# A change to a kernel

A Trainium2 kernel in Tile for eight cores. Each change is traced through the code before it is run; then its result is given, and at the end why.

## The inputs

From the reference program:

~~~python
D_MODEL = 2048
BATCH = 1
SEQ = 512
DEPTH = 1
PLE_DIM = 256
SG_HEADS = 4
SG_HEAD_DIM = 128
SG_WIDTH = SG_HEADS * SG_HEAD_DIM
SG_CHUNK = 128
SC_GROUPS = 4
SC_GROUP_DIM = 128
SC_WIDTH = SC_GROUPS * SC_GROUP_DIM
SC_KERNEL = 3
GDN_HEADS = 8
GDN_HEAD_DIM = 128
GDN_WIDTH = GDN_HEADS * GDN_HEAD_DIM
GDN_CONV = 4
GDN_CHUNK = 64
MIX_WIDTH = SG_WIDTH + SC_WIDTH + GDN_WIDTH
D_FF = 4 * D_MODEL
EPS = 1e-6
IN_SIZES = (2 * SG_WIDTH, 3 * SC_WIDTH, 3 * GDN_WIDTH, GDN_WIDTH, GDN_HEADS, GDN_HEADS)
IN_COLS = int(sum(IN_SIZES))
IN_SPLITS = [int(s) for s in np.cumsum(IN_SIZES)[:-1]]
kernel_name = "hybrid_sgu_shortconv_gdn_block"
_first_inputs = setup_float32
_narrow_inputs = setup_float32
~~~

The reference program's inputs, by name, type and shape, before any split over the cores:

~~~text
x: bfloat16 [1, 512, 2048]
p: bfloat16 [1, 1, 512, 256]
norm_mix: bfloat16 [1, 2048]
w_in: bfloat16 [1, 2048, 6672]
sg_ln_g: bfloat16 [1, 512]
sg_ln_b: bfloat16 [1, 512]
sg_w: bfloat16 [1, 4, 128, 128]
sg_b: bfloat16 [1, 4, 128]
sc_conv: bfloat16 [1, 3, 512]
gdn_conv: bfloat16 [1, 4, 3072]
gdn_a_log: bfloat16 [1, 8]
gdn_dt_bias: bfloat16 [1, 8]
gdn_norm: bfloat16 [1, 128]
out_norm_a: bfloat16 [1, 512]
out_norm_b: bfloat16 [1, 512]
w_o: bfloat16 [1, 2048, 2048]
norm_ffn: bfloat16 [1, 2048]
w_ff1: bfloat16 [1, 2048, 8192]
w_ff2: bfloat16 [1, 8192, 2048]
norm_ple: bfloat16 [1, 2048]
w_ple_gate: bfloat16 [1, 2048, 2048]
w_ple_proj: bfloat16 [1, 256, 2048]
norm_final: bfloat16 [2048]
~~~

## The kernel

This version passes the check below. Parts that the changes do not touch are left out, as marked.

~~~python
import math
from collections import deque
import numpy as np
import ml_dtypes
from concourse import mybir, bass
BF = mybir.dt.bfloat16
F32 = mybir.dt.float32
OP = mybir.AluOpType
AF = mybir.ActivationFunctionType
G8 = [list(range(8))]
ALL = ("core_a", "core_b", "hbm")
PAIR = ("core_a", "core_b")
EPS = 1e-6
def input_shard_spec():
    return {
        "p": (None, None, ALL, None),
        "sg_ln_g": (None, PAIR),
        "sg_ln_b": (None, PAIR),
        "sg_w": (None, PAIR, None, None),
        "sg_b": (None, PAIR, None),
        "sc_conv": (None, None, PAIR),
        "gdn_a_log": (None, ALL),
        "gdn_dt_bias": (None, ALL),
        "out_norm_a": (None, PAIR),
        "out_norm_b": (None, PAIR),
        "w_o": (None, None, ALL),
        "norm_ffn": (None, ALL),
        "w_ff1": (None, None, ALL),
        "w_ff2": (None, ALL, None),
    }
R_SC, R_GN, R_OA, R_OB, R_SB, R_NF, R_PLE, R_B = 0, 3, 4, 5, 6, 7, 9, 25
def constants():
    i = np.arange(128)
    I, J = i[:, None], i[None, :]
    c = {}
    c["ident"] = (I == J).astype(np.float32)
    c["ident2"] = c["ident"]
    for s in range(7):
        c["m%d" % s] = ((I >> (s + 1) == J >> (s + 1)) & ((I >> s) & 1 == 1) & ((J >> s) & 1 == 0)).astype(np.float32)
    c["tril"] = (J <= I).astype(np.float32)
    c["triu"] = (I <= J).astype(np.float32)
    c["pair"] = (I % 64 == J % 64).astype(np.float32)
    c["up"] = np.where(J > I, 1e30, 0).astype(np.float32)
    names = list(c)
    return names, np.stack([c[n] for n in names], 1).astype(ml_dtypes.bfloat16)
def kernel(tc, ins, outs):
    nc = tc.nc
    out = outs[0]
    PE, DV, AC, PO, SP = nc.tensor, nc.vector, nc.scalar, nc.gpsimd, nc.sync
    pid = SP.partition_id()
    pidv = DV.partition_id()
    pidp = PO.partition_id()
    pida = AC.partition_id()
    with tc.sbuf_pool(name="big", bufs=1) as big, tc.sbuf_pool(name="sb", bufs=1) as sb, tc.psum_pool(name="ps", bufs=1) as pp:
        BANKS = {"A": (0, 2), "B": (2, 4), "C": (6, 2)}
        def bank(name, tag, dt=F32):
            first, n = BANKS[tag]
            return pp.tile([128, 512 if dt == F32 else 1024], dt, name=name, tag=tag, bufs=n, offset=first * 2048)
        def one_bank(name, i):
            return pp.tile([128, 512], F32, name=name, offset=i * 2048)
        def st(shape, dt, name, **kw):
            return sb.tile(shape, dt, name=name, **kw)
        def at(off, shape, name, dt=BF, **kw):
            return big.tile(shape, dt, name=name, offset=off, **kw)
        def after(waiter, earlier):
            tc.add_manual_dep(waiter.ins, earlier.ins.name, mybir.DependencyInfo(mybir.DependencyClass.Sync, mybir.DependencyReason.DATA), reason="paced load")
        onesb = st([128, 128], BF, "onesb")
        DV.memset(onesb[:], 1.0)
        onec = st([128, 1], F32, "onec")
        DV.memset(onec[:], 1.0)
# ... lines 71 to 79 left out
        def keep_busy(n):
            for _ in range(n):
                PE.matmul(dumb[:], lhsT=dum[:, 0:128], rhs=dum[:], start=True, stop=True)
        with tc.manual_schedule(engines={mybir.EngineType.PE, mybir.EngineType.Activation, mybir.EngineType.DVE, mybir.EngineType.Pool}):
# ... lines 84 to 95 left out
            C = {n: cbt[:, j - 2, :] for j, n in enumerate(cn) if j >= 2}
# ... lines 97 to 99 left out
            def wload(off, col, n, name, dyn):
                t = at(off, [128, 16, n], name)
                SP.dma_start(out=t[:], in_=wbig[:, :, bass.ds(col + dyn * n, n)])
                return t
            w_ab = st([128, 16, 16], BF, "w_ab")
            SP.dma_start(out=w_ab[:], in_=wbig[:, :, 6656:6672])
            wk = at(32896, [128, 16, 128], "wk")
            for hf in range(2):
                SP.dma_start(out=wk[:, hf * 8:hf * 8 + 8, :], in_=wbig[:, hf * 8:hf * 8 + 8, bass.ds(3584 + pid * 128, 128)])
            SP.dma_start(out=cbt[:], in_=cbd[:, 2:, :])
            SP.dma_start(out=prmG[:], in_=ins["gdn_conv"][0].rearrange("j (s h c) -> j s h c", s=3, h=8)[:, :, bass.ds(pid, 1), :].rearrange("j s o c -> j s (o c)"))
            wv = wload(32896 + 8192, 4608, 128, "wv", pid)
            wq = wload(32896 + 4096, 2560, 128, "wq", pid)
# ... lines 113 to 115 left out
            for j in range(2):
                SP.dma_start(out=wsg[:, :, j, :], in_=wbig[:, :, bass.ds(512 * j + hp * 128, 128)])
            wsc = at(65792, [128, 16, 3, 128], "wsc")
            for j in (1, 2, 0):
                SP.dma_start(out=wsc[:, :, j, :], in_=wbig[:, :, bass.ds(1024 + 512 * j + hp * 128, 128)])
            xown = st([128, 4, 256], BF, "xown")
            SP.dma_start(out=xown[:], in_=ins["x"][0].rearrange("(t p) c -> p t c", p=128)[:, :, bass.ds(pid * 256, 256)])
            wo = at(78080, [128, 16, 256], "wo")
            SP.dma_start(out=wo[:], in_=ins["w_o"][0].rearrange("(k p) c -> p k c", p=128))
            wf1 = [at(86272 + 8192 * i, [128, 16, 256], "wf1_%d" % i) for i in range(4)]
            def load_ff1(i):
                return SP.dma_start(out=wf1[i][:], in_=ins["w_ff1"][0].rearrange("(k p) c -> p k c", p=128)[:, :, i * 256:(i + 1) * 256])
            load_ff1(0)
            load_ff1(1)
            nfb = st([128, 2, 512], BF, "nfb")
            for hf in range(2):
                SP.dma_start(out=nfb[hf * 64:hf * 64 + 64, :, :], in_=ins["norm_final"][:].rearrange("(b h c) -> h b c", b=2, h=2)[hf].partition_broadcast(64))
            dtb = st([128, 2], BF, "dtb")
            PO.dma_start(out=dtb[:, 0:1], in_=ins["gdn_dt_bias"][:, :].partition_broadcast(128).rearrange("p a b -> p (a b)"))
            PO.dma_start(out=dtb[:, 1:2], in_=ins["gdn_a_log"][:, :].partition_broadcast(128).rearrange("p a b -> p (a b)"))
            prmB = st([R_B, 128], BF, "prmB")
            PO.dma_start(out=prmB[R_SC:R_SC + 3, :], in_=ins["sc_conv"][0])
            PO.dma_start(out=prmB[R_GN:R_GN + 1, :], in_=ins["gdn_norm"][:, :])
            PO.dma_start(out=prmB[R_OA:R_OA + 1, :], in_=ins["out_norm_a"][:, :])
            PO.dma_start(out=prmB[R_OB:R_OB + 1, :], in_=ins["out_norm_b"][:, :])
            PO.dma_start(out=prmB[R_SB:R_SB + 1, :], in_=ins["sg_b"][0])
            PO.dma_start(out=prmB[R_NF:R_NF + 2, :], in_=ins["norm_ffn"][0].rearrange("(r c) -> r c", c=128))
            PO.dma_start(out=prmB[R_PLE:R_PLE + 16, :], in_=ins["norm_ple"][0].rearrange("(r c) -> r c", c=128))
            ones32 = st([128, 128], F32, "ones32")
            DV.memset(ones32[:], 1.0)
# ... lines 146 to 149 left out
            eal = st([128, 1], F32, "eal")
            AC.activation(out=eal[:], in_=dtb[:, 1:2], func=AF.Exp)
            def rsq(o, i):
                PO.tensor_tensor(out=o, in0=i, in1=mhalf[:, 0:o.shape[-1]], op=OP.pow)
            def param_cols(prm, n, name, tag="A"):
                b = bank(name + "b", tag, BF)
                PE.transpose(b[:, 0:n], prm[:], ident[0:n, 0:n])
                t = st([128, n], F32, name)
                DV.tensor_copy(out=t[:], in_=b[:, 0:n])
                return t
            pcA = param_cols(prmA, 16, "pcA")
            sqx = at(139520, [128, 16, 512], "sqx")
# ... lines 162 to 164 left out
            for i in range(4):
                for j in range(4):
                    k = 4 * i + j
                    src = xT[i][:, j, :]
                    if j == 1 or j == 3:
                        AC.activation(out=sqx[:, k, :], in_=src, func=AF.Square)
                    else:
                        (DV if j == 0 else PO).tensor_tensor(out=sqx[:, k, :], in0=src, in1=src, op=OP.mult)
                    DV.tensor_scalar(out=xnT[:, k, 2:514], in0=src, scalar1=pcA[:, k:k + 1], scalar2=None, op0=OP.mult)
                for j in (0, 1, 3, 2):
                    for t in range(4):
                        PE.matmul(ssb[:, t:t + 1], lhsT=sqx[:, 4 * i + j, t * 128:(t + 1) * 128], rhs=onesb[:, 0:1], start=False, stop=(i == 3 and j == 2 and t == 3))
                keep_busy(4 if i < 3 else 1)
            ab = bank("ab", "C")
            def ab_mm(i):
                for k in range(16):
                    PE.matmul(ab[:, i * 16:i * 16 + 16], lhsT=xnT[:, k, 2 + i * 128:2 + i * 128 + 128], rhs=w_ab[:, k, :], start=(k == 0), stop=(k == 15))
            for i in range(4):
                ab_mm(i)
            sst = st([128, 4], F32, "sst")
            DV.tensor_scalar(out=sst[:], in0=ssb[:, 0:4], scalar1=1.0 / 2048, scalar2=EPS, op0=OP.mult, op1=OP.add)
            rx = st([128, 4], F32, "rx")
            rsq(rx[:], sst[:])
            sgw_raw = st([128, 128], BF, "sgw_raw")
            PO.dma_start(out=sgw_raw[:], in_=ins["sg_w"][0, 0])
            lnb = st([128, 2, 128], BF, "lnb")
            PO.dma_start(out=lnb[:, 0, :], in_=ins["sg_ln_g"][:, :].partition_broadcast(128).rearrange("p a b -> p (a b)"))
            PO.dma_start(out=lnb[:, 1, :], in_=ins["sg_ln_b"][:, :].partition_broadcast(128).rearrange("p a b -> p (a b)"))
            pt = st([64, 256], BF, "pt")
            PO.dma_start(out=pt[:], in_=ins["p"][0, 0])
            xh = at(57472, [128, 16, 258], "xh")
            tha = (pida % 2) * 256
            th_ = (pidp % 2) * 256
            def xh_copy(q):
                AC.copy(out=xh[:, q * 4:q * 4 + 4, :], in_=xnT[:, q * 4:q * 4 + 4, bass.ds(tha, 258)])
            xh_copy(0)
            xh_copy(1)
            def rows_diag(r, n):
                dd = at(147712, [128, 4, 128], "rsd", tag="rsd", bufs=2)
                for c in range(n):
                    DV.tensor_scalar(out=dd[:, c, :], in0=ident, scalar1=r[:, c:c + 1], scalar2=None, op0=OP.mult)
                return dd
            def rows_mm(dd, n, name, tag):
                w = bank(name + "rw", tag)
                for c in range(n):
                    PE.matmul(w[:, c * 128:(c + 1) * 128], lhsT=onesb[:], rhs=dd[:, c, :], start=True, stop=True)
                return w
            def sum_cols(sq, n, name, tag):
                b = bank(name + "ss", tag)
                for c in range(n):
                    PE.matmul(b[:, c:c + 1], lhsT=sq[:, c * 128:(c + 1) * 128], rhs=onesb[:, 0:1], start=True, stop=True)
                return b[:, 0:n]
            dgc = st([128, 15, 128], BF, "dgc")
            rdx = rows_diag(rx, 4)
            abv = ab[:, 0:64].rearrange("p (i c) -> p i c", c=16)
            av = st([128, 4], F32, "av")
            bv = st([128, 4], F32, "bv")
            DV.tensor_tensor(out=av[:].unsqueeze(2), in0=abv[:, :, bass.ds(pidv, 1)], in1=rx[:].unsqueeze(2), op=OP.mult)
            DV.tensor_scalar(out=av[:], in0=av[:], scalar1=dtb[:, 0:1], scalar2=None, op0=OP.add)
            na = st([128, 4], F32, "na")
# ... lines 225 to 244 left out
            def need(key):
                while key not in V:
                    fill(0.01 - owed[0])
            def later(cost, f):
                todo.append((cost, f))
            V = {}
            def mm_job(name, n_mm, cost, mm, tag="A"):
                def step(i):
                    def f():
                        if i == 0:
                            V[name] = bank(name, tag)
                        mm(V[name], i)
                    return f
                return [(cost, step(i)) for i in range(n_mm)]
            def proj_job(w, name):
                return mm_job(name, 16, 0.263, lambda b, k: PE.matmul(b[:], lhsT=w[:, k, :], rhs=xnT[:, k, 2:514], start=(k == 0), stop=(k == 15)))
            def silu2(y, name):
                th = at(143616, [128, 512], "th", tag="th", bufs=2)
                AC.activation(out=th[:], in_=y, func=AF.Tanh, scale=0.5)
                o = st([128, 512], BF, name)
                DV.scalar_tensor_tensor(out=o[:], in0=th[:], scalar=1.0, in1=y, op0=OP.add, op1=OP.mult)
                return o
            def pre_(name):
                pre = st([128, 515], BF, "pre", tag="pre", bufs=2)
                DV.memset(pre[:, 0:3], 0.0)
                DV.tensor_tensor(out=pre[:, 3:515], in0=V[name + "p"][:], in1=rrow[:, 2:514], op=OP.mult)
                V[name + "pre"] = pre
            def cv_(s, name):
                pre = V[name + "pre"]
                cv = bank(name + "cv", "A")
                for j in range(4):
                    PE.matmul(cv[:], lhsT=dgc[:, 4 * s + j, :], rhs=pre[:, j:j + 512], start=(j == 0), stop=(j == 3))
                V[name + "2"] = silu2(cv[:], name + "2")
            def sq_(name):
                sq = at(145664, [128, 512], "sq", tag="sq", bufs=2)
                AC.activation(out=sq[:], in_=V[name + "2"][:], func=AF.Square)
                V[name + "sq"] = sq
            def tok(src, name, tag):
                b = bank(name, tag, BF)
                for c in range(4):
                    PE.transpose(b[:, c * 128:(c + 1) * 128], src[:, c * 128:(c + 1) * 128], ident)
                return b[:, 0:512].rearrange("p (c d) -> p c d", c=4)
            def bc(col):
                return col.unsqueeze(2).broadcast_to([128, 4, 128])
            CH = [slice(c * 128, (c + 1) * 128) for c in range(4)]
# ... lines 290 to 299 left out
            def vt_():
                vt = tok(V["v2"], "vt", "C")
                DV.tensor_tensor(out=vk[:, :, 0:128], in0=vt, in1=bc(V["hbr"][:]), op=OP.mult)
                V["vt"] = vt
            def q_ss():
                b = sum_cols(V["qsq"][:], 4, "q", "C")
                bq = st([128, 4], F32, "bq")
                DV.tensor_scalar(out=bq[:], in0=b, scalar1=4 * EPS, scalar2=128 * EPS, op0=OP.add, op1=OP.mult)
                V["bq"] = bq
# ... lines 309 to 323 left out
            def uv_mm(b, i):
                n, k = i // 16, i % 16
                PE.matmul(b[:, n * 256:(n + 1) * 256], lhsT=xh[:, k, 2 + n * 128:2 + n * 128 + 128], rhs=wsg[:, k, :, :].rearrange("p a b -> p (a b)"), start=(k == 0), stop=(k == 15))
# ... lines 327 to 348 left out
                    PO.tensor_scalar(out=dgc[:, 12 + j, :], in0=ident, scalar1=V["pcB"][:, R_SC + j:R_SC + j + 1], scalar2=None, op0=OP.mult)
# ... lines 350 to 360 left out
                DV.tensor_scalar(out=zg[:], in0=z2[:], scalar1=V["pcB"][:, R_GN:R_GN + 1], scalar2=0.5, op0=OP.mult, op1=OP.mult)
# ... lines 362 to 392 left out
            def sc_mm(j):
                lo, n = (2, 256) if j == 0 else (0, 258)
                return mm_job("scp%d" % j, 16, 0.134, lambda b, k: PE.matmul(b[:, 0:n], lhsT=wsc[:, k, j, :], rhs=xh[:, k, lo:258], start=(k == 0), stop=(k == 15)))
# ... lines 396 to 410 left out
                    DV.scalar_tensor_tensor(out=ya[:], in0=fb[:, n * 128:(n + 1) * 128], scalar=V["pcB"][:, R_SB:R_SB + 1], in1=V["g2"][:, n, 0, :], op0=OP.add, op1=OP.mult)
# ... lines 412 to 425 left out
            def yat_():
                b = bank("yaT", "C")
                for n in range(2):
                    PE.matmul(b[:, n * 128:(n + 1) * 128], lhsT=V["ya"][n][:], rhs=V["da"][n][:], start=True, stop=True)
                AC.activation(out=ysg[:], in_=b[:, 0:256], func=AF.Copy, scale=V["pcB"][:, R_OA:R_OA + 1])
            def sc1_():
                gcs_ = st([128, 258], BF, "gcs")
                DV.tensor_tensor(out=gcs_[:], in0=V["scp1"][:, 0:258], in1=V["rh2"][:], op=OP.mult)
                V["gcs"] = gcs_
            def sc2_():
                gm = st([128, 258], BF, "gm")
                DV.tensor_tensor(out=gm[:], in0=V["scp2"][:, 0:258], in1=V["gcs"][:], op=OP.mult)
                V["gm"] = gm
# ... lines 439 to 464 left out
            def y_out():
                w = rows_mm(V["ydd"], 2, "y", "C")
                DV.scalar_tensor_tensor(out=ysc[:], in0=V["yb"][:], scalar=V["pcB"][:, R_OB:R_OB + 1], in1=w[:, 0:256], op0=OP.mult, op1=OP.mult)
# ... lines 468 to 526 left out
            UT = [None, None]
            def mask(e, s):
                e.tensor_tensor(out=nM[s][:], in0=negA[:], in1=C["m%d" % s].unsqueeze(1).broadcast_to([128, 4, 128]), op=OP.mult)
# ... lines 530 to 548 left out
            def scal_a():
                DV.tensor_tensor(out=gd[:], in0=gcol[:, 4:8], in1=gcol[:, 0:4], op=OP.subtract)
                AC.activation(out=egc[:, 0:8], in_=gcol[:], func=AF.Exp)
                AC.activation(out=egc[:, 8:12], in_=gd[:], func=AF.Exp)
                AC.activation(out=erow[:], in_=grow[:], func=AF.Exp)
            def scal_b():
                DV.tensor_tensor(out=bex[:], in0=beta[:], in1=egc[:, 0:4], op=OP.mult)
                DV.tensor_tensor(out=bex[:], in0=bex[:], in1=kr2[:], op=OP.mult)
                DV.scalar_tensor_tensor(out=hbr[:], in0=beta[:], scalar=0.5, in1=kr[:], op0=OP.mult, op1=OP.mult)
                V["hbr"] = hbr
            def kt_():
                V["kt"] = tok(k2_, "kt", "C")
            def kbe_():
                DV.tensor_tensor(out=vk[:, :, 128:256], in0=V["kt"], in1=bc(bex[:]), op=OP.mult)
            def ktail_():
                DV.tensor_tensor(out=ktail[:], in0=V["kt"], in1=bc(egc[:, 8:12]), op=OP.mult)
            extra = deque([scal_a, scal_b, kt_, kbe_, ktail_])
            Ws = [None, None]
            def half(name, i):
                return pp.tile([128, 512], F32, name=name, tag="inv%d" % i, bufs=1, offset=(2 + i) * 2048)
# ... lines 569 to 601 left out
            U = [UT[c // 2][:, 0, (c % 2) * 128:(c % 2) * 128 + 128] for c in range(4)]
# ... lines 603 to 619 left out
            xc = ex.__enter__()
            def send(j, src):
                xc.remote_dma_broadcast_einops(yA[j][:], src[:], remote_sem=xc.sems[j], repeat="R p f -> S p R f")
                order.append(j)
            S = [None] * 4
# ... lines 625 to 630 left out
            def s_first(c):
                sb_[c] = bank("sb%d" % c, "B")
                PE.matmul(sb_[c][:, 0:128], lhsT=ktail[:, c, :], rhs=sol[:, c, 0:128], start=True, stop=(c == 0))
# ... lines 634 to 642 left out
            def v_part(c):
                vb = bank("vn%d" % c, "B")
                PE.matmul(vb[:, 0:128], lhsT=nkcdT[:, CH[c]], rhs=S[c][:], start=True, stop=True)
                DV.tensor_tensor(out=vnew[:, c, :], in0=vb[:, 0:128], in1=sol[:, c, 0:128], op=OP.add)
            def mn_part(c):
                b = bank("mn%d" % c, "B")
                PE.matmul(b[:, 0:128], lhsT=sol[:, c, 128:256], rhs=ktail[:, c, :], start=True, stop=True)
                AC.activation(out=mn[:, CH[c]], in_=b[:, 0:128], func=AF.Copy, scale=-1.0)
# ... lines 651 to 672 left out
            def o_norm_c(h):
                w = rows_mm(V["odd%d" % h], 2, "o%d" % h, "B")
                yc[h] = st([128, 256], BF, "yc%d" % h)
                DV.tensor_tensor(out=yc[h][:], in0=w[:, 0:256], in1=V["og%d" % h][:], op=OP.mult)
# ... lines 677 to 708 left out
            for j in order:
                xc.wait_inc(xc.sems[j], 16, acquire=[yA[j][:]])
            ex.__exit__(None, None, None)
            pcB = V["pcB"]
            hg = at(135424, [128, 2, 512], "hg")
            hr = at(137472, [128, 8, 2, 64], "hr")
            h2 = [bank("h2_%d" % c, "C") for c in range(2)]
            CT = [slice(0, 128), slice(128, 256)]
            for ct in range(2):
                PE.matmul(h2[ct][:], lhsT=rrow[:, 0:1].broadcast_to([128, 128]), rhs=wo[:, 0:2, :], start=True, stop=False)
                for i in range(4):
                    PE.matmul(h2[ct][:, CH[i]], lhsT=xown[:, i, CT[ct]], rhs=ident, start=False, stop=False)
            def wo_part(j, ct, last):
                if j < 2:
                    for k in range(8):
                        PE.matmul(h2[ct][:, j * 256:j * 256 + 256], lhsT=wo[:, 8 + k, CT[ct]], rhs=yA[j][:, k, :], start=False, stop=(last and k == 7))
                else:
                    for k in range(4):
                        PE.matmul(h2[ct][:], lhsT=wo[:, 4 * (j - 2) + k, CT[ct]], rhs=yA[j][:, 2 * k:2 * k + 2, :], start=False, stop=(last and k == 3))
            for j in order[:3]:
                for ct in range(2):
                    wo_part(j, ct, False)
            hA = [at(119040 + 8192 * c, [128, 8, 512], "hA%d" % c) for c in range(2)]
            hT = st([128, 16, 64], BF, "hT")
            with tc.collective(replica_groups=G8, shared_outs=[hA[0][:], hA[1][:], hT[:]], sems=3) as cc:
                for ct in range(2):
                    wo_part(order[3], ct, True)
                    AC.activation(out=hg[:, ct, :], in_=h2[ct][:], func=AF.Copy, scale=pcB[:, R_NF + ct:R_NF + ct + 1])
                    cc.remote_dma_broadcast_einops(hA[ct][:], hg[:, ct, :], remote_sem=cc.sems[ct], repeat="R p f -> S p R f")
                    DV.tensor_copy(out=hr[:, :, ct, :], in_=h2[ct][:].rearrange("p (s t) -> p s t", s=8))
                cc.remote_dma_broadcast_einops(hT[:].rearrange("p (r a) f -> p r a f", a=2), hr[:], remote_sem=cc.sems[2], rearrange="R p S a f -> S p R a f")
                for ct in range(2):
                    cc.wait_inc(cc.sems[ct], 16, acquire=[hA[ct][:]])
                cc.wait_inc(cc.sems[2], 16, acquire=[hT[:]])
            hid = at(135424, [128, 8, 512], "hid")
            def ff1_part(b, m, ct):
                first = None
                for r in range(8):
                    i_ = PE.matmul(b[:], lhsT=wf1[m // 2][:, 2 * r + ct, (m % 2) * 128:(m % 2) * 128 + 128], rhs=hA[ct][:, r, :], start=(ct == 0 and r == 0), stop=(ct == 1 and r == 7))
                    first = first or i_
                return first
            def ff1_end(b, m):
                r = st([128, 512], BF, "rl1", tag="rl1", bufs=2)
                AC.activation(out=r[:], in_=b[:], func=AF.Relu)
                DV.tensor_tensor(out=hid[:, m, :], in0=r[:], in1=r[:], op=OP.mult)
            wf2 = [at(4096 * k, [128, 2048], "wf2_%d" % k) for k in range(8)]
            wg = [at((32896 if k < 8 else 86272) + 4096 * (k % 8), [128, 2048], "wg%d" % k) for k in range(16)]
            wp = at(65792, [128, 2, 2048], "wp")
            def load_gate(k):
                after(SP.dma_start(out=wg[k][:], in_=ins["w_ple_gate"][0, k * 128:(k + 1) * 128, :]), firsts[0])
            fb1 = [one_bank("f1_%d" % m, m) for m in range(4)]
            firsts = [ff1_part(fb1[m], m, 0) for m in range(4)]
            after(load_ff1(2), firsts[0])
            after(load_ff1(3), firsts[0])
            for k in range(8):
                after(SP.dma_start(out=wf2[k][:], in_=ins["w_ff2"][0, k * 128:(k + 1) * 128, :]), firsts[0])
            after(SP.dma_start(out=wp[:], in_=ins["w_ple_proj"][0].rearrange("(k p) c -> p k c", p=128)), firsts[0])
            for k in range(8):
                load_gate(k)
            for m in range(4):
                ff1_part(fb1[m], m, 1)
                ff1_end(fb1[m], m)
            for k in range(8, 12):
                load_gate(k)
            hq = at(82176, [128, 16, 64], "hq")
            PO.tensor_tensor(out=hq[:], in0=hT[:], in1=hT[:], op=OP.mult)
            b = one_bank("hss", 6)
            for k in range(16):
                PE.matmul(b[0:64, 0:1], lhsT=hq[:, k, :], rhs=onesb[:, 0:1], start=(k == 0), stop=(k == 15))
            rv = st([64, 1], F32, "rv")
            DV.tensor_scalar(out=rv[:], in0=b[0:64, 0:1], scalar1=1.0 / 2048, scalar2=EPS, op0=OP.mult, op1=OP.add)
            DV.reciprocal(out=rv[:], in_=rv[:])
            rdg = st([64, 64], F32, "rdg")
            DV.tensor_scalar(out=rdg[:], in0=ident[0:64, 0:64], scalar1=rv[:], scalar2=None, op0=OP.mult)
            b = one_bank("r2b", 7)
            PE.matmul(b[:, 0:64], lhsT=ones32[0:64, :], rhs=rdg[:], start=True, stop=True)
            r2 = st([128, 64], F32, "r2")
            DV.tensor_copy(out=r2[:], in_=b[:, 0:64])
            b = pp.tile([128, 1024], BF, name="ptp", offset=6 * 2048)
            for k in range(2):
                PE.transpose(b[:, k * 64:(k + 1) * 64], pt[:, k * 128:(k + 1) * 128], ident[0:64, 0:64])
            pT = st([128, 2, 64], BF, "pT")
            DV.tensor_copy(out=pT[:].rearrange("p a b -> p (a b)"), in_=b[:, 0:128])
            for m in range(4, 8):
                b = one_bank("f1_%d" % m, m - 4)
                ff1_part(b, m, 0)
                ff1_part(b, m, 1)
                ff1_end(b, m)
                if m == 5:
                    load_gate(12)
                    load_gate(13)
            load_gate(14)
            load_gate(15)
            pj = at(78080, [128, 2, 512], "pj")
            for bb in range(2):
                b = one_bank("pjb%d" % bb, 6 + bb)
                for k in range(2):
                    for hf in range(2):
                        c0 = bb * 1024 + hf * 512
                        PE.matmul(b[hf * 64:hf * 64 + 64, :], lhsT=pT[:, k, :], rhs=wp[:, k, c0:c0 + 512], start=(k == 0), stop=(k == 1), tile_position=(0, hf * 64))
                AC.activation(out=pj[:, bb, :], in_=b[:], func=AF.Copy, scale=0.5)
            PIECES = [(0, 4), (4, 4), (8, 4), (12, 2), (14, 2)]
            snd = [at(143616 + 1024 * lo, [128, 8, n, 64], "snd%d" % q) for q, (lo, n) in enumerate(PIECES)]
            rcv = [at(119040 + 1024 * lo, [128, 8, n, 64], "rcv%d" % q) for q, (lo, n) in enumerate(PIECES)]
            h3 = at(73984, [128, 16, 64], "h3")
            h3g = at(76032, [128, 16, 64], "h3g")
            gt = [one_bank("gt%d" % i, 4 + i) for i in range(2)]
            ht = [one_bank("ht%d" % i, 6 + i) for i in range(2)]
            pair = st([128, 128], F32, "pair")
            PO.tensor_copy(out=pair[:], in_=C["pair"])
            def ff2_cols(q, j):
                lo, n = PIECES[q]
                b = pp.tile([128, 512], F32, name="f2", tag="f2", bufs=3, offset=0)
                c0 = (lo + j) * 128
                for k in range(8):
                    PE.matmul(b[:], lhsT=wf2[k][:, c0:c0 + 128], rhs=hid[:, k, :], start=(k == 0), stop=(k == 7))
                o = snd[q][:, :, j, :]
                src = b[:].rearrange("p (s t) -> p s t", s=8)
                AC.copy(out=o, in_=src)
                if j == n - 1:
                    cc.remote_dma_broadcast_einops(rcv[q][:], snd[q][:], remote_sem=cc.sems[q], rearrange="R p S a f -> S p R a f")
                    cc.wait_inc(cc.sems[q], 16, acquire=[rcv[q][:]])
            def sum_piece(q):
                lo, n = PIECES[q]
                b = one_bank("f2s%d" % q, 3)
                for r in range(8):
                    PE.matmul(b[:, 0:n * 64], lhsT=ident, rhs=rcv[q][:, r, :, :], start=(r == 0), stop=(r == 7))
                t = at(84224, [128, 4, 64], "h3t", F32, tag="h3t", bufs=2)
                ks = slice(lo, lo + n)
                DV.tensor_tensor(out=t[:, 0:n, :], in0=b[:, 0:n * 64].rearrange("p (a f) -> p a f", a=n), in1=r2[:].unsqueeze(1).broadcast_to([128, n, 64]), op=OP.mult)
                DV.tensor_tensor(out=h3[:, ks, :], in0=t[:, 0:n, :], in1=hT[:, ks, :], op=OP.add)
                DV.tensor_tensor(out=h3g[:, ks, :], in0=h3[:, ks, :], in1=pcB[:, R_PLE + lo:R_PLE + lo + n].unsqueeze(2).broadcast_to([128, n, 64]), op=OP.mult)
            def gate_piece(q):
                lo, n = PIECES[q]
                for k in range(lo, lo + n):
                    hf = (k // 4) % 2
                    PE.matmul(ht[k // 8][hf * 64:hf * 64 + 64, (k % 4) * 128:(k % 4) * 128 + 128], lhsT=h3[:, k, :], rhs=ident, start=True, stop=True, tile_position=(0, hf * 64))
                for k in range(lo, lo + n):
                    for bb in range(2):
                        for hf in range(2):
                            c0 = bb * 1024 + hf * 512
                            PE.matmul(gt[bb][hf * 64:hf * 64 + 64, :], lhsT=h3g[:, k, :], rhs=wg[k][:, c0:c0 + 512], start=(k == 0), stop=(k == 15), tile_position=(0, hf * 64))
            with tc.collective(replica_groups=G8, shared_outs=[r[:] for r in rcv], sems=len(PIECES)) as cc:
                for q, j in ((0, 0), (0, 1), (0, 2), (0, 3), (1, 0), (1, 1)):
                    ff2_cols(q, j)
                sum_piece(0)
                ff2_cols(1, 2)
                gate_piece(0)
                ff2_cols(1, 3)
                ff2_cols(2, 0)
                ff2_cols(2, 1)
                sum_piece(1)
                ff2_cols(2, 2)
                gate_piece(1)
                ff2_cols(2, 3)
                ff2_cols(3, 0)
                ff2_cols(3, 1)
                sum_piece(2)
                ff2_cols(4, 0)
                ff2_cols(4, 1)
                gate_piece(2)
            sum_piece(3)
            gate_piece(3)
            sum_piece(4)
            gate_piece(4)
            def toknorm(src, name, bk):
                s2 = st([128, 2], F32, name + "s")
                for bb in range(2):
                    AC.activation(out=st([128, 512], BF, "jk", tag="jk")[:], in_=src[bb], func=AF.Square, accum_out=s2[:, bb:bb + 1])
                b = one_bank(name, bk)
                PE.matmul(b[:, 0:2], lhsT=pair[:], rhs=s2[:], start=True, stop=True)
                t = st([128, 2], F32, name + "t")
                DV.tensor_copy(out=t[:], in_=b[:, 0:2])
                v = st([128, 1], F32, name + "v")
                DV.tensor_tensor(out=v[:], in0=t[:, 0:1], in1=t[:, 1:2], op=OP.add)
                DV.tensor_scalar(out=v[:], in0=v[:], scalar1=1.0 / 2048, scalar2=EPS, op0=OP.mult, op1=OP.add)
                rsq(v[:], v[:])
                return v
            r3 = toknorm([ht[0][:], ht[1][:]], "n3", 0)
            r3h = st([128, 1], F32, "r3h")
            DV.tensor_scalar(out=r3h[:], in0=r3[:], scalar1=0.5, scalar2=None, op0=OP.mult)
            h4 = at(82176, [128, 2, 512], "h4", F32)
            for bb in range(2):
                tg = st([128, 512], BF, "tg", tag="tg", bufs=2)
                AC.activation(out=tg[:], in_=gt[bb][:], func=AF.Tanh, scale=r3h[:])
                DV.scalar_tensor_tensor(out=tg[:], in0=tg[:], scalar=1.0, in1=pj[:, bb, :], op0=OP.add, op1=OP.mult)
                DV.tensor_tensor(out=h4[:, bb, :], in0=ht[bb][:], in1=tg[:], op=OP.add)
            r4 = toknorm([h4[:, 0, :], h4[:, 1, :]], "n4", 1)
            fo = at(80128, [128, 2, 512], "fo")
            fA = [at(119040 + 8192 * bb, [128, 8, 512], "fA%d" % bb) for bb in range(2)]
            ov_ = out[0].rearrange("(r t) (b h c) -> h b t r c", r=8, b=2, h=2)
            with tc.collective(replica_groups=G8, shared_outs=[fA[0][:], fA[1][:]], sems=2) as cc:
                for bb in range(2):
                    DV.scalar_tensor_tensor(out=fo[:, bb, :], in0=h4[:, bb, :], scalar=r4[:], in1=nfb[:, bb, :], op0=OP.mult, op1=OP.mult)
                    cc.remote_dma_broadcast_einops(fA[bb][:], fo[:, bb, :], remote_sem=cc.sems[bb], repeat="R p f -> S p R f")
                    cc.wait_inc(cc.sems[bb], 16, acquire=[fA[bb][:]])
            for bb in range(2):
                for hf in range(2):
                    (SP if hf else AC).dma_start(out=ov_[hf, bb], in_=fA[bb][hf * 64:hf * 64 + 64, :, :])
~~~

## The check

Each version is built for the chip and then run in the instruction-level simulator with its race detector on. The run must end, and the outputs must be finite and agree with the reference within bounds. A version can fail by a data race, a semaphore race, a deadlock, NaN or inf, wrong values, a read of memory that it has not written, or a refusal by the build. The simulator fills memory that was never written with NaN and refuses most reads of bytes that still belong to an earlier tile. Tile gives a tile its slot at its first write; tiles of one tag take their slots in the order in which the code first writes them, while other ready work may be reordered; a deadlock over slots is found when the kernel is built.

## Change 1, to the kernel above

~~~diff
--- before.py
+++ after.py
@@ -13,7 +13,6 @@
 EPS = 1e-6
 def input_shard_spec():
     return {
-        "p": (None, None, ALL, None),
         "sg_ln_g": (None, PAIR),
         "sg_ln_b": (None, PAIR),
         "sg_w": (None, PAIR, None, None),
@@ -39,7 +38,7 @@
         c["m%d" % s] = ((I >> (s + 1) == J >> (s + 1)) & ((I >> s) & 1 == 1) & ((J >> s) & 1 == 0)).astype(np.float32)
     c["tril"] = (J <= I).astype(np.float32)
     c["triu"] = (I <= J).astype(np.float32)
-    c["pair"] = (I % 64 == J % 64).astype(np.float32)
+    c["pair"] = (I % 32 == J % 32).astype(np.float32)
     c["up"] = np.where(J > I, 1e30, 0).astype(np.float32)
     names = list(c)
     return names, np.stack([c[n] for n in names], 1).astype(ml_dtypes.bfloat16)
@@ -127,9 +126,9 @@
                 return SP.dma_start(out=wf1[i][:], in_=ins["w_ff1"][0].rearrange("(k p) c -> p k c", p=128)[:, :, i * 256:(i + 1) * 256])
             load_ff1(0)
             load_ff1(1)
-            nfb = st([128, 2, 512], BF, "nfb")
-            for hf in range(2):
-                SP.dma_start(out=nfb[hf * 64:hf * 64 + 64, :, :], in_=ins["norm_final"][:].rearrange("(b h c) -> h b c", b=2, h=2)[hf].partition_broadcast(64))
+            nfb = st([128, 512], BF, "nfb")
+            for q in range(4):
+                SP.dma_start(out=nfb[q * 32:q * 32 + 32, :], in_=ins["norm_final"][q * 512:(q + 1) * 512].partition_broadcast(32))
             dtb = st([128, 2], BF, "dtb")
             PO.dma_start(out=dtb[:, 0:1], in_=ins["gdn_dt_bias"][:, :].partition_broadcast(128).rearrange("p a b -> p (a b)"))
             PO.dma_start(out=dtb[:, 1:2], in_=ins["gdn_a_log"][:, :].partition_broadcast(128).rearrange("p a b -> p (a b)"))
@@ -191,7 +190,8 @@
             PO.dma_start(out=lnb[:, 0, :], in_=ins["sg_ln_g"][:, :].partition_broadcast(128).rearrange("p a b -> p (a b)"))
             PO.dma_start(out=lnb[:, 1, :], in_=ins["sg_ln_b"][:, :].partition_broadcast(128).rearrange("p a b -> p (a b)"))
             pt = st([64, 256], BF, "pt")
-            PO.dma_start(out=pt[:], in_=ins["p"][0, 0])
+            for h in range(2):
+                PO.dma_start(out=pt[h * 32:h * 32 + 32, :], in_=ins["p"][0, 0, bass.ds(pidp * 32 + h * 256, 32), :])
             xh = at(57472, [128, 16, 258], "xh")
             tha = (pida % 2) * 256
             th_ = (pidp % 2) * 256
@@ -735,7 +735,7 @@
                     wo_part(order[3], ct, True)
                     AC.activation(out=hg[:, ct, :], in_=h2[ct][:], func=AF.Copy, scale=pcB[:, R_NF + ct:R_NF + ct + 1])
                     cc.remote_dma_broadcast_einops(hA[ct][:], hg[:, ct, :], remote_sem=cc.sems[ct], repeat="R p f -> S p R f")
-                    DV.tensor_copy(out=hr[:, :, ct, :], in_=h2[ct][:].rearrange("p (s t) -> p s t", s=8))
+                    DV.tensor_copy(out=hr[:, :, ct, :].rearrange("p s (h t) -> p h s t", h=2), in_=h2[ct][:].rearrange("p (h s t) -> p h s t", h=2, s=8))
                 cc.remote_dma_broadcast_einops(hT[:].rearrange("p (r a) f -> p r a f", a=2), hr[:], remote_sem=cc.sems[2], rearrange="R p S a f -> S p R a f")
                 for ct in range(2):
                     cc.wait_inc(cc.sems[ct], 16, acquire=[hA[ct][:]])
@@ -756,6 +756,9 @@
             wp = at(65792, [128, 2, 2048], "wp")
             def load_gate(k):
                 after(SP.dma_start(out=wg[k][:], in_=ins["w_ple_gate"][0, k * 128:(k + 1) * 128, :]), firsts[0])
+            dumb2 = one_bank("dumb2", 5)
+            for _ in range(6):
+                PE.matmul(dumb2[:], lhsT=wo[:, 0, 0:128], rhs=wo[:, 0:2, :], start=True, stop=True)
             fb1 = [one_bank("f1_%d" % m, m) for m in range(4)]
             firsts = [ff1_part(fb1[m], m, 0) for m in range(4)]
             after(load_ff1(2), firsts[0])
@@ -772,6 +775,11 @@
                 load_gate(k)
             hq = at(82176, [128, 16, 64], "hq")
             PO.tensor_tensor(out=hq[:], in0=hT[:], in1=hT[:], op=OP.mult)
+            def f1_full(m):
+                b = one_bank("f1_%d" % m, m - 4)
+                ff1_part(b, m, 0)
+                ff1_part(b, m, 1)
+                ff1_end(b, m)
             b = one_bank("hss", 6)
             for k in range(16):
                 PE.matmul(b[0:64, 0:1], lhsT=hq[:, k, :], rhs=onesb[:, 0:1], start=(k == 0), stop=(k == 15))
@@ -780,6 +788,7 @@
             DV.reciprocal(out=rv[:], in_=rv[:])
             rdg = st([64, 64], F32, "rdg")
             DV.tensor_scalar(out=rdg[:], in0=ident[0:64, 0:64], scalar1=rv[:], scalar2=None, op0=OP.mult)
+            f1_full(4)
             b = one_bank("r2b", 7)
             PE.matmul(b[:, 0:64], lhsT=ones32[0:64, :], rhs=rdg[:], start=True, stop=True)
             r2 = st([128, 64], F32, "r2")
@@ -789,119 +798,152 @@
                 PE.transpose(b[:, k * 64:(k + 1) * 64], pt[:, k * 128:(k + 1) * 128], ident[0:64, 0:64])
             pT = st([128, 2, 64], BF, "pT")
             DV.tensor_copy(out=pT[:].rearrange("p a b -> p (a b)"), in_=b[:, 0:128])
-            for m in range(4, 8):
-                b = one_bank("f1_%d" % m, m - 4)
-                ff1_part(b, m, 0)
-                ff1_part(b, m, 1)
-                ff1_end(b, m)
-                if m == 5:
-                    load_gate(12)
-                    load_gate(13)
+            f1_full(5)
+            load_gate(12)
+            load_gate(13)
+            f1_full(6)
+            f1_full(7)
             load_gate(14)
             load_gate(15)
             pj = at(78080, [128, 2, 512], "pj")
-            for bb in range(2):
-                b = one_bank("pjb%d" % bb, 6 + bb)
+            for h in range(2):
+                b = one_bank("pjb%d" % h, 6 + h)
                 for k in range(2):
-                    for hf in range(2):
-                        c0 = bb * 1024 + hf * 512
-                        PE.matmul(b[hf * 64:hf * 64 + 64, :], lhsT=pT[:, k, :], rhs=wp[:, k, c0:c0 + 512], start=(k == 0), stop=(k == 1), tile_position=(0, hf * 64))
-                AC.activation(out=pj[:, bb, :], in_=b[:], func=AF.Copy, scale=0.5)
-            PIECES = [(0, 4), (4, 4), (8, 4), (12, 2), (14, 2)]
-            snd = [at(143616 + 1024 * lo, [128, 8, n, 64], "snd%d" % q) for q, (lo, n) in enumerate(PIECES)]
-            rcv = [at(119040 + 1024 * lo, [128, 8, n, 64], "rcv%d" % q) for q, (lo, n) in enumerate(PIECES)]
+                    for q in range(4):
+                        PE.matmul(b[q * 32:q * 32 + 32, :], lhsT=pT[:, k, h * 32:h * 32 + 32], rhs=wp[:, k, q * 512:(q + 1) * 512], start=(k == 0), stop=(k == 1), tile_position=(0, q * 32))
+                AC.activation(out=pj[:, h, :], in_=b[:], func=AF.Copy, scale=0.5)
+            PIECES = [[(0, 8), (8, 8)], [(0, 6), (6, 6), (12, 2), (14, 2)]]
+            snd = [[at(143616 + 8192 * h + 512 * lo, [128, 8, n, 32], "snd%d%d" % (h, q)) for q, (lo, n) in enumerate(PIECES[h])] for h in range(2)]
+            rcv = [[at(119040 + 8192 * h + 512 * lo, [128, 8, n, 32], "rcv%d%d" % (h, q)) for q, (lo, n) in enumerate(PIECES[h])] for h in range(2)]
+            fA = [at(143616 if h == 0 else 119040, [128, 8, 512], "fA%d" % h) for h in range(2)]
             h3 = at(73984, [128, 16, 64], "h3")
             h3g = at(76032, [128, 16, 64], "h3g")
+            fo = at(80128, [128, 2, 512], "fo")
+            h4 = [at(82176 + 2048 * h, [128, 512], "h4_%d" % h, F32) for h in range(2)]
             gt = [one_bank("gt%d" % i, 4 + i) for i in range(2)]
             ht = [one_bank("ht%d" % i, 6 + i) for i in range(2)]
             pair = st([128, 128], F32, "pair")
             PO.tensor_copy(out=pair[:], in_=C["pair"])
-            def ff2_cols(q, j):
-                lo, n = PIECES[q]
-                b = pp.tile([128, 512], F32, name="f2", tag="f2", bufs=3, offset=0)
-                c0 = (lo + j) * 128
+            ss3 = [None, None]
+            hs = [None, None]
+            def ff2_tile(h, j):
+                q = [i for i, (lo, n) in enumerate(PIECES[h]) if lo <= j < lo + n][0]
+                lo, n = PIECES[h][q]
+                b = pp.tile([128, 512], F32, name="f2", tag="f2", bufs=2, offset=0)
                 for k in range(8):
-                    PE.matmul(b[:], lhsT=wf2[k][:, c0:c0 + 128], rhs=hid[:, k, :], start=(k == 0), stop=(k == 7))
-                o = snd[q][:, :, j, :]
-                src = b[:].rearrange("p (s t) -> p s t", s=8)
-                AC.copy(out=o, in_=src)
-                if j == n - 1:
-                    cc.remote_dma_broadcast_einops(rcv[q][:], snd[q][:], remote_sem=cc.sems[q], rearrange="R p S a f -> S p R a f")
-                    cc.wait_inc(cc.sems[q], 16, acquire=[rcv[q][:]])
-            def sum_piece(q):
-                lo, n = PIECES[q]
-                b = one_bank("f2s%d" % q, 3)
-                for r in range(8):
-                    PE.matmul(b[:, 0:n * 64], lhsT=ident, rhs=rcv[q][:, r, :, :], start=(r == 0), stop=(r == 7))
-                t = at(84224, [128, 4, 64], "h3t", F32, tag="h3t", bufs=2)
-                ks = slice(lo, lo + n)
-                DV.tensor_tensor(out=t[:, 0:n, :], in0=b[:, 0:n * 64].rearrange("p (a f) -> p a f", a=n), in1=r2[:].unsqueeze(1).broadcast_to([128, n, 64]), op=OP.mult)
-                DV.tensor_tensor(out=h3[:, ks, :], in0=t[:, 0:n, :], in1=hT[:, ks, :], op=OP.add)
-                DV.tensor_tensor(out=h3g[:, ks, :], in0=h3[:, ks, :], in1=pcB[:, R_PLE + lo:R_PLE + lo + n].unsqueeze(2).broadcast_to([128, n, 64]), op=OP.mult)
-            def gate_piece(q):
-                lo, n = PIECES[q]
+                    PE.matmul(b[:, 0:256], lhsT=wf2[k][:, j * 128:(j + 1) * 128], rhs=hid[:, k, h * 256:h * 256 + 256], start=(k == 0), stop=(k == 7))
+                AC.copy(out=snd[h][q][:, :, j - lo, :], in_=b[:, 0:256].rearrange("p (s t) -> p s t", s=8))
+                if j == lo + n - 1:
+                    sem = cc.sems[2 * h + q]
+                    cc.remote_dma_broadcast_einops(rcv[h][q][:], snd[h][q][:], remote_sem=sem, rearrange="R p S a f -> S p R a f")
+                    cc.wait_inc(sem, 16, acquire=[rcv[h][q][:]])
+            def sum_piece(h, q):
+                lo, n = PIECES[h][q]
+                w = n * 32
+                src = rcv[h][q][:].rearrange("p r a f -> p r (a f)")
+                rb = r2[:, h * 32:h * 32 + 32].unsqueeze(1).broadcast_to([128, n, 32])
+                ks, fs = slice(lo, lo + n), slice(h * 32, h * 32 + 32)
+                last = h == 1 and q >= 2
+                t = at(71936, [128, 8, 32], "h3t", F32, tag="h3t")
+                if last:
+                    b = one_bank("f2s%d" % q, 3)
+                    for r in range(8):
+                        PE.matmul(b[:, 0:w], lhsT=ident, rhs=src[:, r, :], start=(r == 0), stop=(r == 7))
+                    sm = b[:, 0:w].rearrange("p (a f) -> p a f", a=n)
+                else:
+                    t1 = at(65792, [128, 4, 256], "t1", F32, tag="t1")
+                    DV.tensor_tensor(out=t1[:, :, 0:w], in0=src[:, 0:4, :], in1=src[:, 4:8, :], op=OP.add)
+                    t2 = at(69888, [128, 2, 256], "t2", F32, tag="t2")
+                    DV.tensor_tensor(out=t2[:, :, 0:w], in0=t1[:, 0:2, 0:w], in1=t1[:, 2:4, 0:w], op=OP.add)
+                    DV.tensor_tensor(out=t[:, 0:n, :].rearrange("p a f -> p (a f)"), in0=t2[:, 0, 0:w], in1=t2[:, 1, 0:w], op=OP.add)
+                    sm = t[:, 0:n, :]
+                DV.tensor_tensor(out=t[:, 0:n, :], in0=sm, in1=rb, op=OP.mult)
+                DV.tensor_tensor(out=h3[:, ks, fs], in0=t[:, 0:n, :], in1=hT[:, ks, fs], op=OP.add)
+                DV.tensor_tensor(out=h3g[:, ks, fs], in0=h3[:, ks, fs], in1=pcB[:, R_PLE + lo:R_PLE + lo + n].unsqueeze(2).broadcast_to([128, n, 32]), op=OP.mult)
+                if q == 0:
+                    hs[h] = at(72960, [128, 16, 32], "hs", tag="hs")
+                    ss3[h] = one_bank("ss3_%d" % h, 2)
+                (DV if last else PO).tensor_tensor(out=hs[h][:, ks, :], in0=h3[:, ks, fs], in1=h3[:, ks, fs], op=OP.mult)
+            def gate_piece(h, q):
+                lo, n = PIECES[h][q]
+                fs = slice(h * 32, h * 32 + 32)
                 for k in range(lo, lo + n):
-                    hf = (k // 4) % 2
-                    PE.matmul(ht[k // 8][hf * 64:hf * 64 + 64, (k % 4) * 128:(k % 4) * 128 + 128], lhsT=h3[:, k, :], rhs=ident, start=True, stop=True, tile_position=(0, hf * 64))
+                    for qq in range(4):
+                        PE.matmul(gt[h][qq * 32:qq * 32 + 32, :], lhsT=h3g[:, k, fs], rhs=wg[k][:, qq * 512:(qq + 1) * 512], start=(k == 0), stop=(k == 15), tile_position=(0, qq * 32))
                 for k in range(lo, lo + n):
-                    for bb in range(2):
-                        for hf in range(2):
-                            c0 = bb * 1024 + hf * 512
-                            PE.matmul(gt[bb][hf * 64:hf * 64 + 64, :], lhsT=h3g[:, k, :], rhs=wg[k][:, c0:c0 + 512], start=(k == 0), stop=(k == 15), tile_position=(0, hf * 64))
-            with tc.collective(replica_groups=G8, shared_outs=[r[:] for r in rcv], sems=len(PIECES)) as cc:
-                for q, j in ((0, 0), (0, 1), (0, 2), (0, 3), (1, 0), (1, 1)):
-                    ff2_cols(q, j)
-                sum_piece(0)
-                ff2_cols(1, 2)
-                gate_piece(0)
-                ff2_cols(1, 3)
-                ff2_cols(2, 0)
-                ff2_cols(2, 1)
-                sum_piece(1)
-                ff2_cols(2, 2)
-                gate_piece(1)
-                ff2_cols(2, 3)
-                ff2_cols(3, 0)
-                ff2_cols(3, 1)
-                sum_piece(2)
-                ff2_cols(4, 0)
-                ff2_cols(4, 1)
-                gate_piece(2)
-            sum_piece(3)
-            gate_piece(3)
-            sum_piece(4)
-            gate_piece(4)
-            def toknorm(src, name, bk):
-                s2 = st([128, 2], F32, name + "s")
-                for bb in range(2):
-                    AC.activation(out=st([128, 512], BF, "jk", tag="jk")[:], in_=src[bb], func=AF.Square, accum_out=s2[:, bb:bb + 1])
-                b = one_bank(name, bk)
-                PE.matmul(b[:, 0:2], lhsT=pair[:], rhs=s2[:], start=True, stop=True)
-                t = st([128, 2], F32, name + "t")
-                DV.tensor_copy(out=t[:], in_=b[:, 0:2])
-                v = st([128, 1], F32, name + "v")
-                DV.tensor_tensor(out=v[:], in0=t[:, 0:1], in1=t[:, 1:2], op=OP.add)
-                DV.tensor_scalar(out=v[:], in0=v[:], scalar1=1.0 / 2048, scalar2=EPS, op0=OP.mult, op1=OP.add)
+                    for qq in range(4):
+                        PE.matmul(ss3[h][qq * 32:qq * 32 + 32, 0:1], lhsT=hs[h][:, k, :], rhs=onesb[:, 0:1], start=(k == 0), stop=(k == 15), tile_position=(0, qq * 32))
+                for k in range(lo, lo + n):
+                    qq = k // 4
+                    PE.matmul(ht[h][qq * 32:qq * 32 + 32, (k % 4) * 128:(k % 4) * 128 + 128], lhsT=h3[:, k, fs], rhs=ident, start=True, stop=True, tile_position=(0, qq * 32))
+            E_ = {}
+            def ep_a(h):
+                v = st([128, 1], F32, "r3h%d" % h)
+                DV.tensor_scalar(out=v[:], in0=ss3[h][:, 0:1], scalar1=4.0 / 2048, scalar2=4 * EPS, op0=OP.mult, op1=OP.add)
                 rsq(v[:], v[:])
-                return v
-            r3 = toknorm([ht[0][:], ht[1][:]], "n3", 0)
-            r3h = st([128, 1], F32, "r3h")
-            DV.tensor_scalar(out=r3h[:], in0=r3[:], scalar1=0.5, scalar2=None, op0=OP.mult)
-            h4 = at(82176, [128, 2, 512], "h4", F32)
-            for bb in range(2):
+                E_["r3h"] = v
+            def ep_b(h):
                 tg = st([128, 512], BF, "tg", tag="tg", bufs=2)
-                AC.activation(out=tg[:], in_=gt[bb][:], func=AF.Tanh, scale=r3h[:])
-                DV.scalar_tensor_tensor(out=tg[:], in0=tg[:], scalar=1.0, in1=pj[:, bb, :], op0=OP.add, op1=OP.mult)
-                DV.tensor_tensor(out=h4[:, bb, :], in0=ht[bb][:], in1=tg[:], op=OP.add)
-            r4 = toknorm([h4[:, 0, :], h4[:, 1, :]], "n4", 1)
-            fo = at(80128, [128, 2, 512], "fo")
-            fA = [at(119040 + 8192 * bb, [128, 8, 512], "fA%d" % bb) for bb in range(2)]
-            ov_ = out[0].rearrange("(r t) (b h c) -> h b t r c", r=8, b=2, h=2)
-            with tc.collective(replica_groups=G8, shared_outs=[fA[0][:], fA[1][:]], sems=2) as cc:
-                for bb in range(2):
-                    DV.scalar_tensor_tensor(out=fo[:, bb, :], in0=h4[:, bb, :], scalar=r4[:], in1=nfb[:, bb, :], op0=OP.mult, op1=OP.mult)
-                    cc.remote_dma_broadcast_einops(fA[bb][:], fo[:, bb, :], remote_sem=cc.sems[bb], repeat="R p f -> S p R f")
-                    cc.wait_inc(cc.sems[bb], 16, acquire=[fA[bb][:]])
-            for bb in range(2):
-                for hf in range(2):
-                    (SP if hf else AC).dma_start(out=ov_[hf, bb], in_=fA[bb][hf * 64:hf * 64 + 64, :, :])
+                AC.activation(out=tg[:], in_=gt[h][:], func=AF.Tanh, scale=E_["r3h"][:])
+                DV.scalar_tensor_tensor(out=tg[:], in0=tg[:], scalar=1.0, in1=pj[:, h, :], op0=OP.add, op1=OP.mult)
+                DV.tensor_tensor(out=h4[h][:], in0=ht[h][:], in1=tg[:], op=OP.add)
+            def ep_c(h):
+                s4 = st([128, 1], F32, "s4_%d" % h)
+                AC.activation(out=st([128, 512], BF, "jk", tag="jk")[:], in_=h4[h][:], func=AF.Square, accum_out=s4[:])
+                E_["s4"] = s4
+            def ep_d(h):
+                b = one_bank("n4_%d" % h, 3)
+                PE.matmul(b[:, 0:1], lhsT=pair[:], rhs=E_["s4"][:], start=True, stop=True)
+                v = st([128, 1], F32, "r4_%d" % h)
+                DV.tensor_scalar(out=v[:], in0=b[:, 0:1], scalar1=1.0 / 2048, scalar2=EPS, op0=OP.mult, op1=OP.add)
+                rsq(v[:], v[:])
+                E_["r4"] = v
+            def ep_e(h):
+                DV.scalar_tensor_tensor(out=fo[:, h, :], in0=h4[h][:], scalar=E_["r4"][:], in1=nfb[:], op0=OP.mult, op1=OP.mult)
+                sem = cc.sems[6 + h]
+                cc.remote_dma_broadcast_einops(fA[h][:], fo[:, h, :], remote_sem=sem, repeat="R p f -> S p R f")
+                cc.wait_inc(sem, 16, acquire=[fA[h][:]])
+            def ep_f(h):
+                ov = out[0, h * 256:(h + 1) * 256, :].rearrange("(r t) (q c) -> q t r c", r=8, q=4)
+                for q in range(4):
+                    (SP if q % 2 == 0 or h == 0 else AC).dma_start(out=ov[q], in_=fA[h][q * 32:q * 32 + 32, :, :])
+            with tc.collective(replica_groups=G8, shared_outs=[r[:] for rr in rcv for r in rr] + [f[:] for f in fA], sems=8) as cc:
+                for j in range(16):
+                    ff2_tile(0, j)
+                    if j == 13:
+                        sum_piece(0, 0)
+                for j in range(6):
+                    ff2_tile(1, j)
+                    if j == 3:
+                        sum_piece(0, 1)
+                gate_piece(0, 0)
+                gate_piece(0, 1)
+                ep_a(0)
+                ff2_tile(1, 6)
+                ff2_tile(1, 7)
+                ep_b(0)
+                ff2_tile(1, 8)
+                ff2_tile(1, 9)
+                ep_c(0)
+                sum_piece(1, 0)
+                ff2_tile(1, 10)
+                ep_d(0)
+                ff2_tile(1, 11)
+                ep_e(0)
+                ff2_tile(1, 12)
+                ff2_tile(1, 13)
+                gate_piece(1, 0)
+                ff2_tile(1, 14)
+                sum_piece(1, 1)
+                ff2_tile(1, 15)
+                gate_piece(1, 1)
+                for q in (2, 3):
+                    sum_piece(1, q)
+                    gate_piece(1, q)
+                ep_a(1)
+                ep_b(1)
+                ep_c(1)
+                ep_d(1)
+                ep_e(1)
+            ep_f(0)
+            ep_f(1)
~~~

### Trace

1. The diff, in order.
 - `p` loses its shard spec.
 - `c["pair"]` becomes modulo 32.
 - `nfb` becomes [128,512], filled by four DMAs.
 - `pt` is filled by two 32-row DMAs.
 - `hr` is filled through a (h s t) split.
 - `dumb2` adds six matmuls in bank 5.
 - The loop m=4..7 becomes `f1_full`, with m=4 moved ahead of `r2b`.
 - `pj` is per token half, in banks 6 and 7.
 - `snd`, `rcv`, `fA`, `h4`, `t1`, `t2`, `h3t` and `hs` get new offsets; `ss3` is in bank 2, `f2` in banks 0-1, `f2s` and `n4` in bank 3.
 - One collective has 8 semaphores and shares both `rcv` and `fA`; `ep_a` to `ep_f` are the epilogue.

2. Token mapping. The `hr` source is `"p (h s t) -> p h s t"`, so core s gets tokens h·256 + s·32 + t at column h·32 + t of `hT`. `pt` rows h·32.. come from `pidp * 32 + h * 256`. For core 7 and h=1 that is rows 480 to 511 of 512, which exist because the unsharded `p` has 512 rows. `snd[h]` takes `hid[:, k, h*256:h*256+256]`, split as (s t) with t=32. The output uses `h*256` and `"(r t) (q c) -> q t r c"`. All four agree.

3. `nfb`: 4 DMAs × 32 partitions cover 128, and group q holds channels q·512 onward. In `ht`, k=0 goes to quadrant 0 column 0, k=7 to quadrant 1 column 384, and k=15 to quadrant 3 column 384, so channel k·128 = 512·(k//4) + 128·(k%4). `gt` and `pj` use q·512 as well. The layouts match.

4. `dumb2`. Bank 5 belonged to tag B, whose readers on DVE and ACT precede in program order. Both operands come from `wo`, loaded long before, with sizes 128×128 and 128×512. Does `hq` at 82176, inside `wo` (78080 to 86272), overwrite it? `hq` is a later tile there, so its Pool write waits for `wo`'s last reader, now `dumb2`. Nothing reads `dumb2`. `gt[1]` in bank 5 starts each quadrant with start=True.

5. `f1_full(4)` uses bank 0, read earlier by `ff1_end(fb1[0], 0)`. PE order is now hss, f1_4, r2b. `rdg` needs only hss, and the DVE square for m=4 needs ACT's Relu of f1_4, which precedes r2b. No cycle forms. Gates 12 to 15 wait for `wf1` readers and are issued after the matching calls.

6. Bytes in `big`. `t1` 65792+4096=69888; `t2` +2048=71936; `h3t` +1024=72960; `hs` +1024=73984; `h3` to 76032; `h3g` to 78080; `pj` to 80128; `fo` to 82176; two `h4` to 86272, where `wg8` begins. `wp` (65792 to 73984) is read by the `pj` matmuls before `t1`. `rcv` spans 119040 to 135424, `hid` ends at 143616, and `snd` spans 143616 to 160000, as before. The sums are exact.

7. PSUM accumulation. Four `gt[h]` groups share a bank but lie in different quadrants; the Trainium skill's PSUM page says a `first_mm` clears the bank × the written quadrants, so they are independent. `ht` starts every block with start=True in one quadrant; this clears bits and not data, and none accumulate. `ss3[h]` uses column 0 of each quadrant, start at k=0 and stop at k=15, with no other group in bank 2 meanwhile. `ss3[1]` follows the `ep_a(0)` read, and full [128,1] is written before it is read.

8. `sum_piece`. For (0,0), n=8 and w=256: two bf16 [128,4,256] slices go to fp32, then 2, then 1. For (1,0), w=192. For (1,2), n=2, w=64 and PE sums 8 blocks. The adds into `t1`, `t2` and `t` write fp32, and Pool touches only SBUF (`h3`, `hs`). `hs[1]` reuses the single `hs` slot; its first write is in `sum_piece(1,0)`, coded after `gate_piece(0,1)`, the last reader of `hs[0]`.

9. Arithmetic. `ep_a` gives (4·ms+4·eps)^-0.5 = 0.5·rsqrt, the former `r3h`. `pair` modulo 32 sums the four quadrants of one token, and `s4` is one column per half. Both equal the old norms.

10. Engine cycles. PE `ff2_tile(1,8)` needs the ACT copy of tile 6, which precedes `ep_b`'s Tanh. Tanh needs Pool's pow, after `gate_piece(0,1)`. The n4 matmul needs `ep_c`, which needs `h4`, which needs `ep_b`. `sum_piece(1,0)` needs semaphore 2, sent at j=5. Every dependence points backwards, and cores follow the same send order. Semaphores 0-1, 2-5 and 6-7 are each used once with 16.

11. `fA[1]` lies over `rcv[0]` (119040 to 127232). Can a peer write it while this core still reads `rcv[0]`? A peer's `fo[:,1]` needs this core's last half-1 piece, sent after `ff2_tile(1,15)`. PE reached that after `gate_piece(0,1)`, which needs the DVE results of `sum_piece(0,1)`. The chain orders it.

12. `fA[0]` lies over `snd[0]` (143616 to 151808). Can peer X write it while this core's send to peer Z still reads `snd[0]`? X's receipt of `rcv[0]` proves only the part for X. X's DVE also runs `sum_piece(1,0)` before `ep_d(0)`, so X has semaphore 2 from this core, whose send was issued after `snd[0][1]`'s. The Trainium skill says a semaphore write lands only after every earlier write of that SDMA engine; this covers the engines shared by the two sends. Whether they share all engines is not printed, so the closing is partial.

13. Overlapping `shared_outs` in one collective: does entry need `fA[1]` and `rcv[0]` at once? The printed waits name `acquire=[fA[h][:]]` only at the late wait, where `snd[0]` and `rcv[0]` have had their last local uses in code. How entry treats the list is not printed, so no cycle can be derived from it.

14. `ep_f` issues reads of `fA` after the acquiring waits. `fo` halves are disjoint, so `ep_e(1)` does not touch the half in flight.

15. Weighing. Mapping, bytes, banks, accumulation and engine order all close. The riskiest access is the remote write to `fA[0]` over `snd[0]`, then the overlapping shared list; a race or slot deadlock there stays possible. The lines that speak for safety are `sum_piece(1, 0)` ahead of `ep_d(0)` and the late `acquire`. The forecast is a pass, with moderate confidence.

Verdict before the run: it passes the check (chance of passing: 60 in 100).

### Result

The version deadlocked.

~~~text
concourse.bass_interp.DeadlockException: Deadlock detected!
Tile fA1_1505 (needed by I-1517, InstRemoteDMABroadcastHostgenTriggerAnt from kernel.py::910) is waiting for a slot of tag 'offset=119040 bytes=8192 bufs=1 align_bytes=32' of pool 'big' (bufs=1); live tiles on the bytes of that tag's free slots: rcv00_1498, rcv01_1499.
Tile f2_1539 (needed by I-1540, InstMatmult from kernel.py::834) is waiting for a slot of tag 'f2' (without tag= or offset=, a tile's tag is its name) of pool 'ps' (bufs=2); all of that tag's slots are held by f2_1519, f2_1529.
If the tiles on a line above must be live at the same time, raise bufs= for their tag or give some of them another tag.
If tiles on the same bytes must be live at the same time, give one of them other bytes, for example with offset= or a larger ring window.
Core 0, ins I-1518, InstRegisterAlu from kernel.py::910 deadlocked waiting for instruction I-1517, InstRemoteDMABroadcastHostgenTriggerAnt from kernel.py::910 to start in instruction I-1518
Core 0, ins I-1528, InstTensorCopy from kernel.py::835 deadlocked waiting for instruction I-1517, InstRemoteDMABroadcastHostgenTriggerAnt from kernel.py::910 to start in instruction I-1528
Core 0, ins I-1538, InstTensorCopy from kernel.py::835 deadlocked waiting for instruction I-1528, InstTensorCopy from kernel.py::835 to start in instruction I-1538
Core 0, ins I-1541, InstMatmult from kernel.py::834 deadlocked waiting for instruction I-1540, InstMatmult from kernel.py::834 to start in instruction I-1541
Core 0, ins I-1542, InstMatmult from kernel.py::834 deadlocked waiting for instruction I-1541, InstMatmult from kernel.py::834 to start in instruction I-1542
Core 0, ins I-1547, InstMatmult from kernel.py::834 deadloc
~~~

## Trying a fix

The first line names `fA1_1505`, needed by I-1517 at line 910. Counted through the patched code, that is the `with tc.collective` line: entry needs every `shared_outs` tile at once. Bytes 119040 to 127232 are held by `rcv00` and `rcv01`, whose last reads come inside the block, so entry never starts. I-1528, the first `AC.copy` into `snd[0]`, waits behind it; the copies stop, and both `f2` slots stay held, which explains the second line. The message is cut after that. `fA[0]` over `snd[0]` is the same slip. The change's single shared list set it off. `fA` must be offered only after `snd[0]` and `rcv[0]` are dead. A second collective after the last `ff2_tile` does that on the same bytes; separate bytes would need 16384 more, in a space whose total is not printed.

~~~diff
--- before.py
+++ after.py
@@ -901,5 +901,5 @@
             def ep_e(h):
                 DV.scalar_tensor_tensor(out=fo[:, h, :], in0=h4[h][:], scalar=E_["r4"][:], in1=nfb[:], op0=OP.mult, op1=OP.mult)
-                sem = cc.sems[6 + h]
+                sem = cc.sems[h]
                 cc.remote_dma_broadcast_einops(fA[h][:], fo[:, h, :], remote_sem=sem, repeat="R p f -> S p R f")
                 cc.wait_inc(sem, 16, acquire=[fA[h][:]])
@@ -908,5 +908,5 @@
                 for q in range(4):
                     (SP if q % 2 == 0 or h == 0 else AC).dma_start(out=ov[q], in_=fA[h][q * 32:q * 32 + 32, :, :])
-            with tc.collective(replica_groups=G8, shared_outs=[r[:] for rr in rcv for r in rr] + [f[:] for f in fA], sems=8) as cc:
+            with tc.collective(replica_groups=G8, shared_outs=[r[:] for rr in rcv for r in rr], sems=6) as cc:
                 for j in range(16):
                     ff2_tile(0, j)
@@ -930,5 +930,4 @@
                 ep_d(0)
                 ff2_tile(1, 11)
-                ep_e(0)
                 ff2_tile(1, 12)
                 ff2_tile(1, 13)
@@ -937,4 +936,6 @@
                 sum_piece(1, 1)
                 ff2_tile(1, 15)
+            with tc.collective(replica_groups=G8, shared_outs=[f[:] for f in fA], sems=2) as cc:
+                ep_e(0)
                 gate_piece(1, 1)
                 for q in (2, 3):
~~~

The first entry now needs only `rcv`. The second follows the last read of `rcv[0]` and the sends from `snd[0]`, so both `fA` tiles find free bytes, and each peer's offer also orders the remote writes that steps 11 and 12 of the trace worried about. `ep_e(0)` still precedes the final gate work. New risk: the second collective opens before the last `rcv[1]` pieces are read, and faults hidden by the deadlock may show. A pass is likelier than not. Chance of passing: 72 in 100.

The patched version passed the check.

The run confirms that splitting the collective removes the deadlock, and that the second one may open before the last `rcv[1]` reads; it was not run on a chip. The patch cures the fault. It gives up one overlap: the send of `ep_e(0)` moves from before `ff2_tile(1, 12)` to after `ff2_tile(1, 15)`. No run tested alone whether `fA[0]` over `snd[0]` would also have blocked. By Tile's ordering it would: overlapping tiles placed by offset keep their first writes in program order, so the first copy into `snd[0]`, coded after the opening, would wait for the last read of `fA[0]` in `ep_f(0)`, which itself needs the pieces sent from `snd[0]`. The code shows no other place to mend.

## Why change 1 failed

The rule, from the message, is that a tile of the shared list needs its slot when the collective opens, not at the send that fills it. The two `rcv` tiles are already live at that opening, before any piece has been sent, which agrees with this. Before the change, `fA` was listed in a later collective of its own, after every `rcv` piece had been summed, and no tile written after `snd` lay over it.

On a chip. The build stops while the instructions are being ordered, so no program exists and nothing reaches a chip.

The trace in hindsight. Step 13 put the right question, "does entry need `fA[1]` and `rcv[0]` at once?", then closed it by saying no cycle could be derived, because the printed waits name `fA` only late. By default `wait_inc` executes nothing: it declares that the semaphore will gain a count, and makes this core's later reads and writes of the named buffer wait for it; here `fA` is already in the shared list of the opening, so the place of its wait says nothing about when the tile takes its slot. Step 15 repeated the error when it counted the late `acquire` as a line that speaks for safety. The printed code argues otherwise: peers write into all listed buffers, and each collective whose list is printed in the kernel before the change lists disjoint tiles.

Step 10, "Every dependence points backwards", left the claim at the opening out and is false for that reason, as is the statement in step 15 that the engine order closes. Step 11 ordered peer writes and left out slot allocation on this core. Step 12 used arrival at X as evidence of a send to Z, and admitted that it closed only partly. The patched version keeps `fA[0]` over `snd[0]`, but offers it in a collective that opens after the last piece is sent, so the question no longer rests on semaphore 2.

To carry over. When one collective's `shared_outs` is widened, compare the byte ranges of all its entries: all of them need their slots when the collective opens, so a buffer that reuses another's bytes belongs in a later collective or on bytes of its own. Compare them also with every tile that is written on the same bytes between the opening and the buffer's own use.
